# A change to a kernel

A Trainium2 kernel in Tile for eight cores. Each change is traced through the code before it is run; then its result is given, and at the end why.

## The inputs

From the reference program:

~~~python
D_MODEL = 2048
BATCH = 1
SEQ = 128
DEPTH = 1
DEC_BATCH = 1
DEC_SEQ = 256
PAST_LEN = 128
GRID_W = 64
HEAD_DIM = 128
D_MIX = D_MODEL
D_ATTN = D_MIX // 2
D_CONV = D_MIX - D_ATTN
N_HEADS = D_ATTN // HEAD_DIM
N_KV_HEADS = 2
GQA_GROUP = N_HEADS // N_KV_HEADS
D_KV = N_KV_HEADS * HEAD_DIM
CONV_WIDTH = 3
N_EXPERTS = 16
EC_CAPACITY_FACTOR = 2
D_FF_EXPERT = D_MODEL // 2
Q_BLOCK = 128
ROPE_THETA = 10000.0
RMS_EPS = 1e-6
D_IN_PROJ = D_ATTN + 2 * D_KV + 3 * D_CONV
N_MOD = 6
kernel_name = "hybrid_attn_shortconv_ec_moe_dit_step"
_drawn_inputs = setup_float32
def setup_float32(seed: int = 0) -> dict:
    key = jax.random.key(0)
    ks = jax.random.split(key, 24)
    f32 = jnp.float32
    nrm = lambda k, shape, s: jax.random.normal(k, shape, f32) * s
    d_in_s = D_MODEL ** -0.5
    return {
        "x_prompt": nrm(ks[0], (BATCH, SEQ, D_MODEL), 1.0),
        "x_sample": nrm(ks[1], (DEC_BATCH, DEC_SEQ, D_MODEL), 1.0),
        "cache_k": nrm(ks[2], (DEC_BATCH, DEPTH, PAST_LEN, N_KV_HEADS, HEAD_DIM), 1.0),
        "cache_v": nrm(ks[3], (DEC_BATCH, DEPTH, PAST_LEN, N_KV_HEADS, HEAD_DIM), 1.0),
        "c": nrm(ks[4], (DEC_BATCH, D_MODEL), 1.0),
        "c_ctx": nrm(ks[5], (D_MODEL,), 1.0),
        "w_ada": nrm(ks[6], (DEPTH, D_MODEL, N_MOD * D_MODEL), 0.5 * d_in_s),
        "b_ada": nrm(ks[7], (DEPTH, N_MOD * D_MODEL), 0.02),
        "g_norm1": 1.0 + nrm(ks[8], (DEPTH, D_MODEL), 0.02),
        "w_in": nrm(ks[9], (DEPTH, D_MODEL, D_IN_PROJ), d_in_s),
        "g_q": 1.0 + nrm(ks[10], (DEPTH, HEAD_DIM), 0.02),
        "g_k": 1.0 + nrm(ks[11], (DEPTH, HEAD_DIM), 0.02),
        "conv_w": nrm(ks[12], (DEPTH, CONV_WIDTH, D_CONV), CONV_WIDTH ** -0.5),
        "g_attn_out": 1.0 + nrm(ks[13], (DEPTH, D_ATTN), 0.02),
        "g_conv_out": 1.0 + nrm(ks[14], (DEPTH, D_CONV), 0.02),
        "w_out": nrm(ks[15], (DEPTH, D_MIX, D_MODEL), D_MIX ** -0.5),
        "g_norm2": 1.0 + nrm(ks[16], (DEPTH, D_MODEL), 0.02),
        "w_router": nrm(ks[17], (DEPTH, D_MODEL, N_EXPERTS), d_in_s),
        "w_gate": nrm(ks[18], (DEPTH, N_EXPERTS, D_MODEL, D_FF_EXPERT), d_in_s),
        "w_up": nrm(ks[19], (DEPTH, N_EXPERTS, D_MODEL, D_FF_EXPERT), d_in_s),
        "w_down": nrm(ks[20], (DEPTH, N_EXPERTS, D_FF_EXPERT, D_MODEL), D_FF_EXPERT ** -0.5),
    }
def setup_float32(seed=0):
    import zlib
    import numpy as np
    out = dict(_drawn_inputs(seed))
    spreads = {}
    factors = {'g_norm1': 2.997, 'g_q': 8.0, 'g_attn_out': 8.0, 'g_conv_out': 8.0, 'g_norm2': 8.0}
    for name, (base, spread) in spreads.items():
        noise = np.random.default_rng([zlib.crc32(name.encode()), seed]).standard_normal(out[name].shape)
        drawn = base * np.exp(spread * noise) if base else spread * noise
        out[name] = __import__('jax').numpy.asarray(drawn.astype(out[name].dtype))
    for name, factor in factors.items():
        out[name] = (out[name] * factor).astype(out[name].dtype)
    return out
def setup_inputs():
    return {k: jnp.asarray(v).astype(jnp.bfloat16) for k, v in setup_float32(0).items()}
~~~

## The kernel

This version passes the check below. Parts that the changes do not touch are left out, as marked.

~~~python
import numpy as np
import ml_dtypes
from contextlib import ExitStack, nullcontext
from concourse import mybir
import concourse.bass as bass
from concourse.replica_groups import get_cc_xor_peer_info
BF = mybir.dt.bfloat16
F32 = mybir.dt.float32
F16 = mybir.dt.float16
ALU = mybir.AluOpType
ACTF = mybir.ActivationFunctionType
AX = mybir.AxisListType
ALL = ("core_a", "core_b", "hbm")
GROUPS = [list(range(8))]
EPS = 1e-6
def input_shard_spec():
    return {
        "g_norm2": (None, ALL),
        "w_out": (None, None, ALL),
        "w_router": (None, ALL, None),
        "w_gate": (None, ALL, None, None),
        "w_up": (None, ALL, None, None),
        "w_down": (None, ALL, None, None),
    }
def _tables():
# ... lines 26 to 28 left out
    for d in range(128):
        if d % 64 < 32:
            bf[d + 32, 160 + d] = -1.0
        else:
            bf[d - 32, 160 + d] = 1.0
    fc = np.zeros((128, 2, 64), np.float32)
# ... lines 35 to 41 left out
    for r in range(8):
        rl[r, :, 0] = r < 4
        rl[r, :, 1] = r >= 4
        kv = (r // 2) if r < 4 else 0
        rl[r, :, 2] = kv == 0
        rl[r, :, 3] = kv == 1
    return bf.astype(ml_dtypes.bfloat16), fc.reshape(128, 128), rl
def kernel(tc, ins, outs):
    nc = tc.nc
    V, S, G, T, D = nc.vector, nc.scalar, nc.gpsimd, nc.tensor, nc.sync
# ... lines 52 to 55 left out
    SYNC = mybir.DependencyInfo(mybir.DependencyClass.Sync, mybir.DependencyReason.DATA)
    with ExitStack() as es:
        P1 = es.enter_context(tc.sbuf_pool(name="p1", bufs=1))
        W = es.enter_context(tc.sbuf_pool(name="w", bufs=15))
        B12 = es.enter_context(tc.sbuf_pool(name="b12", bufs=2))
        PS = es.enter_context(tc.psum_pool(name="ps", bufs=2))
        def big(name):
            return PS.tile([128, 1024], F32, name=name, tag="big", bufs=2)
        def sm(name, shape=None, dt=F32):
            return PS.tile(shape or [128, 512], dt, name=name, tag="sm", bufs=4)
        def f3(name, shape=None, dt=F32):
            return P1.tile(shape or [128, 2, 384], dt, name=name, tag="f3", bufs=7)
        def k1(name, shape, dt=F32):
            return P1.tile(shape, dt, name=name, tag="k1", bufs=6)
        def o15(name, shape=None, dt=F32):
            return P1.tile(shape or [128, 384], dt, name=name, tag="o15", bufs=8)
        bulk = []
        DEPTH = 4
        def bulk_dma(out, in_, depth=DEPTH):
            i = D.dma_start(out=out, in_=in_)
            if len(bulk) >= depth:
                tc.add_manual_dep(i.ins, bulk[-depth].ins.name, SYNC, reason="pace")
            bulk.append(i)
            return i
        rows = P1.tile([128, 128], BF, name="rows")
        V.memset(rows[64:128, :], 0.0)
        tb = P1.tile([128, 288], BF, name="tb")
        S.dma_start(out=tb[:], in_=bf_d[:])
        S.dma_start(out=rows[0:16, :], in_=ins["c_ctx"].rearrange("(k p) -> k p", p=128))
        S.dma_start(out=rows[16:32, :], in_=ins["c"].rearrange("o (k p) -> (o k) p", p=128))
        S.preload_act_table_set("natural_log_exp_and_others")
        x_sb = B12.tile([128, 3, 2048], BF, name="x_sb", tag="b12")
        for t, src in enumerate((ins["x_prompt"][0], ins["x_sample"][0, 0:128, :], ins["x_sample"][0, 128:256, :])):
            for h in range(0, 2048, 1024):
                bulk_dma(x_sb[:, t, h : h + 1024], src[:, h : h + 1024])
        pid = D.partition_id()
        pidg = G.partition_id()
# ... lines 93 to 114 left out
        role = P1.tile([128, 8], F32, name="role")
        G.dma_start(out=role[:], in_=rl_d[bass.ds(pidg, 1), :, :].rearrange("o p f -> (o p) f"))
        fcc = o15("fcc", [128, 2, 64])
        G.dma_start(out=fcc[:].rearrange("p a b -> p (a b)"), in_=fc_d[:])
        fc = f3("fc", [128, 640])
        ident = tb[:, 0:128]
        iot = tb[:, 128:160]
        cs = fc[:, 0:512].rearrange("p (a b) -> p a b", a=2)
        rotT = fc[:, 512:640]
        cs4 = fc[:, 0:512].rearrange("p (a i j) -> p a i j", a=2, i=4)
        for lo, src in ((0, fcc[0:64, :, 0:4].unsqueeze(3)), (64, fcc[64:128].unsqueeze(2))):
            G.tensor_copy(cs4[lo : lo + 64], src.to_broadcast([64, 2, 4, 64]))
        G.tensor_copy(rotT, tb[:, 160:288])
        wav = ins["w_ada"][0].rearrange("(k p) c -> p k c", p=128)
        def load_cols(src, off, name):
            t = W.tile([128, 16, 256], BF, name=name, tag="w")
            for h in range(4):
                bulk_dma(t[:, 4 * h : 4 * h + 4, :], src[:, 4 * h : 4 * h + 4, bass.ds(off, 256)])
            return t
        wa = {}
        for j in (0, 1):
# ... lines 136 to 146 left out
        ck = P1.tile([128, 2, 128], BF, name="ck")
        D.dma_start(out=ck[:], in_=ins["cache_k"][0, 0])
        cv = P1.tile([128, 2, 128], BF, name="cv")
        D.dma_start(out=cv[:], in_=ins["cache_v"][0, 0])
        wr = P1.tile([128, 2, 16], BF, name="wr")
        D.dma_start(out=wr[:], in_=ins["w_router"][0].rearrange("(b p) e -> p b e", p=128))
# ... lines 153 to 156 left out
        wo = W.tile([128, 16, 256], BF, name="wo", tag="w")
# ... lines 158 to 162 left out
        for e in range(2):
            for nm, dst, src in (("g", wg, ins["w_gate"]), ("u", wu, ins["w_up"])):
                v = src[0, e].rearrange("(k p) f -> p k f", p=128)
                for c in range(4):
                    t = W.tile([128, 4, 1024], BF, name=f"w{nm}{e}{c}", tag="w")
                    for h in range(4):
                        bulk_dma(t[:, h, :], v[:, 4 * c + h, :])
                    dst[e, c] = t
        for q in (3, 2, 1, 0):
            for e in range(2):
                wd[e, q] = W.tile([128, 8, 512], BF, name=f"wd{e}{q}", tag="w")
            v = [ins["w_down"][0, e].rearrange("(k p) f -> p k f", p=128) for e in range(2)]
            if q >= 2:
                for e in range(2):
                    for h in range(4):
                        bulk_dma(wd[e, q][:, 2 * h : 2 * h + 2, :], v[e][:, 2 * h : 2 * h + 2, q * 512 : q * 512 + 512])
            else:
                for a in (256, 0):
                    for e in range(2):
# ... lines 182 to 187 left out
        with tc.manual_schedule(engines={T.engine}):
            ones = P1.tile([128, 512], BF, name="ones")
            V.memset(ones[:], 1.0)
            onesf = P1.tile([128, 256], F32, name="onesf")
            V.memset(onesf[:], 1.0)
            epsc = P1.tile([128, 1], F32, name="epsc")
            V.memset(epsc[:], EPS)
            SC = 128 ** -0.5
            lsc = P1.tile([128, 1], F32, name="lsc")
            V.memset(lsc[:], float(np.log(SC)))
            ident16 = P1.tile([128, 128], F16, name="ident16")
            V.tensor_copy(ident16[:], ident)
            identf = P1.tile([128, 128], F32, name="identf")
            V.tensor_copy(identf[:], ident)
            affp = P1.tile([128, 2, 64], F32, name="affp")
            V.memset(affp[:], -1.0)
            hx = []
            for e in range(2):
                h_ = P1.tile([128, 8, 64], BF, name=f"hx{e}")
                V.memset(h_[:], 0.0)
                hx.append(h_)
            ss2 = P1.tile([128, 4], F32, name="ss2")
            V.memset(ss2[:], 0.0)
            def rstd_of(out, in_, n, bias=0.0):
                S.activation(out, in_, ACTF.Ln, bias=epsc[:], scale=1.0 / n)
                return S.activation(out, out, ACTF.Exp, scale=-0.5, bias=bias)
            def warm(n):
                ps = sm("warm")
                for i in range(n):
                    T.matmul(ps[:], lhsT=ones[:, 0:128], rhs=ones[:], start=True, stop=True)
            def mod_mm(ps, n, j):
                for b in range(2):
                    for k in range(16):
                        T.matmul(
                            ps[:, n + 2 * b : n + 2 * b + 2],
                            lhsT=wa[j][:, k, b * 128 : b * 128 + 128],
                            rhs=silT[:, k, :],
                            start=(k == 0),
                            stop=(k == 15),
                        )
            def mod_cols(js, name, ps=None, done=0):
# ... lines 229 to 233 left out
                sb = P1.tile([128, m, 2, 2], F32, name=name)
# ... lines 235 to 239 left out
                )
                return sb
            ss1 = P1.tile([128, 2, 3], F32, name="ss1")
            r1 = P1.tile([128, 3], F32, name="r1")
            xT = B12.tile([128, 16, 384], F16, name="xT", tag="b12")
            vdep, sdep = None, None
            for t in range(3):
                for hh in range(2):
                    xh = x_sb[:, t, hh * 1024 : hh * 1024 + 1024]
                    dep = (sdep, vdep)[hh]
                    with tc.issue_after(dep.ins) if dep is not None else nullcontext():
                        if hh == 1:
                            junk = big("xjunk1")
                            V.scalar_tensor_tensor(
                                junk[:], xh, 1.0, xh, ALU.mult, ALU.mult, accum_out=ss1[:, hh, t : t + 1]
                            )
                        else:
                            junk = f3("xjunk", [128, 1024], BF)
                            sqi = S.activation(junk[:], xh, ACTF.Square, accum_out=ss1[:, hh, t : t + 1])
                            if t == 0:
                                sq0 = sqi
                if t == 0:
                    ctp = sm("ctp", [128, 128], BF)
                    T.transpose(ctp[:, 0:32], rows[0:32, :], ident[0:32, 0:32])
                    cnd = P1.tile([128, 2, 16], F32, name="cnd")
                    cndf = cnd[:].rearrange("p a b -> p (a b)")
                    V.tensor_copy(cndf, ctp[:, 0:32])
                    sg = P1.tile([128, 32], F32, name="sg")
# ... lines 268 to 271 left out
                    silT = P1.tile([128, 16, 2], F16, name="silT")
# ... lines 273 to 275 left out
                rd = P1.tile([128, 128], F16, name="rd", tag="rd", bufs=2)
# ... lines 277 to 285 left out
                for h in range(4):
# ... lines 287 to 297 left out
                    if h % 2 == 0:
                        V.tensor_copy(o, tp[:].rearrange("p (k n) -> p k n", k=4))
                    else:
                        S.copy(o, tp[:].rearrange("p (k n) -> p k n", k=4))
            rtp = sm("rtp", [128, 128], BF)
            T.transpose(rtp[:], rows[:, :], ident)
            cols = P1.tile([128, 128], F32, name="cols")
# ... lines 305 to 314 left out
            mods = P1.tile([128, 8, 8], F32, name="mods")
            with tc.collective(replica_groups=GROUPS, shared_outs=[mods[:]], sems=1, stream="e1") as cc:
                inc = cc.remote_dma_broadcast_einops(
                    mods[:], mod1[:].rearrange("p m b c -> p (m b c)"), remote_sem=cc.sems[0], repeat="R p f -> S p R f"
                )
                cc.wait_inc(cc.sems[0], inc, acquire=[mods[:]])
            warm(5)
            modv = mods[:].rearrange("p r (m b c) -> p r m b c", m=2, b=2)
            A1 = P1.tile([128, 8, 2, 2], F32, name="A1")
# ... lines 324 to 332 left out
            hT = B12.tile([128, 16, 384], F16, name="hT", tag="b12")
            n = 0
            for k in range(16):
                r, b = k // 2, k % 2
                for c, sl in ((0, slice(0, 128)), (1, slice(128, 384))):
                    sc_, sh_ = A1[:, r, b, c : c + 1], modv[:, r, 0, b, c : c + 1]
                    e = "VSVGVSVG"[n % 8] if n >= 4 else "VSVS"[n]
                    if e == "S":
                        S.activation(hT[:, k, sl], xT[:, k, sl], ACTF.Identity, bias=sh_, scale=sc_)
                    else:
                        last_h = (V if e == "V" else G).tensor_scalar(hT[:, k, sl], xT[:, k, sl], sc_, sh_, ALU.mult, ALU.add)
                    if e == "V":
                        last_v = last_h
# ... lines 346 to 349 left out
            def proj_start():
                ps = big("pj")
                return ps[:].rearrange("p (b n) -> p b n", b=2)
            def proj_blk(pv, s, b):
                for k in range(16):
                    T.matmul(
                        pv[:, b, 0:384],
                        lhsT=wi[s][:, k, b * 128 : b * 128 + 128],
                        rhs=hT[:, k, :],
                        start=(k == 0),
                        stop=(k == 15),
                    )
            def norm_sq(sqin, nm):
                sq = o15(nm + "sq", [128, 384], BF)
                S.activation(sq[:], sqin, ACTF.Square)
                return sq
            def norm_rope(src, sq, f, nm, bias):
                ssp = sm("ssp")
                T.matmul(ssp[:, 0:384], lhsT=ones[:, 0:128], rhs=sq[:], start=True, stop=True)
                rp = sm("rp")
                T.matmul(rp[:, 0:256], lhsT=rotT, rhs=src[:, 128:384], start=True, stop=True)
                rs = o15(nm + "rs")
                rstd_of(rs[:], ssp[:, 0:384], 128, bias)
                rt = o15(nm + "rt", [128, 256])
                G.tensor_tensor(src[:, 128:384], src[:, 128:384], cs[:, 0], ALU.mult)
                V.tensor_tensor(rt[:], rp[:, 0:256], cs[:, 1], ALU.mult)
                V.tensor_tensor(src[:, 128:384], src[:, 128:384], rt[:], ALU.add)
                V.tensor_tensor(f, src[:], rs[:], ALU.mult)
            pk = proj_start()
            proj_blk(pk, 1, 0)
# ... lines 380 to 382 left out
            V.scalar_tensor_tensor(kr[:], pk[:, 1, 0:384], m1, kr[:], ALU.mult, ALU.add)
            kraw = f3("kraw")
            S.copy(kraw[:], pk[:, :, 0:384])
            kpr = P1.tile([128, 2, 128], F32, name="kpr")
# ... lines 387 to 392 left out
            kf = P1.tile([128, 384], F16, name="kf")
            norm_rope(ku, ksq, kf[:], "k", 0.0)
            qraw = f3("qraw")
            qf = o15("qf", [128, 2, 384], F16)
            def q_blk(b):
                u = o15(f"qu{b}")
                sq = norm_sq(pq[:, b, 0:384], f"q{b}")
                V.tensor_scalar_mul(u[:], pq[:, b, 0:384], gqc)
                S.activation(qraw[:, b, :], pq[:, b, 0:384], ACTF.Copy, scale=role[:, 1:2])
                return u, sq
            proj_blk(pq, 0, 1)
            u0 = q_blk(0)
# ... lines 405 to 412 left out
            with tc.issue_after(last_v.ins):
                def pick(out, a, b_, shape, nm):
                    tmp = P1.tile(shape, F32, name=nm, tag="pk", bufs=4)
                    V.tensor_scalar_mul(tmp[:], a, m0)
                    V.scalar_tensor_tensor(out, b_, m1, tmp[:], ALU.mult, ALU.add)
                vsel = P1.tile([128, 4, 128], BF, name="vsel")
                pick(vsel[:, 3, :], cv[:, 0, :], cv[:, 1, :], [128, 128], "vtmp2")
                kcs = P1.tile([128, 128], BF, name="kcs")
# ... lines 421 to 423 left out
                kc = P1.tile([128, 128], BF, name="kc")
                V.tensor_copy(kc[:], kcp[:])
            tp_ = f3("tpad", [128, 2, 392])
            G.memset(tp_[:], 0.0)
            V.tensor_mul(tp_[:, :, 1:129], kraw[:, :, 0:128], pv_[:, :, 0:128])
            V.tensor_mul(tp_[:, :, 131:387], kraw[:, :, 128:384], pv_[:, :, 128:384])
            mx = P1.tile([128, 6], F32, name="mx")
            sme = P1.tile([128, 6], F32, name="sme")
# ... lines 432 to 434 left out
            for h, t in units:
                n = 128 if t == 0 else 384
                if h == 1 and t == 1:
                    spb = big("spb")
                sp = sm("sp") if h == 0 or t == 0 else spb[:, (t - 1) * 512 : t * 512]
                if t == 0:
                    T.matmul(sp[:, 0:128], lhsT=qf[:, h, 0:128], rhs=kf[:, 0:128], start=True, stop=True)
                else:
                    q = qf[:, h, t * 128 : t * 128 + 128]
                    T.matmul(sp[:, 0:256], lhsT=q, rhs=kf[:, 128:384], start=True, stop=True)
# ... lines 445 to 459 left out
            vout = P1.tile([128, 2, 128], BF, name="vout")
# ... lines 461 to 466 left out
            S.copy(xoT[:].rearrange("p b n -> p (b n)"), xop[:].rearrange("p b t n -> p (b t n)"))
            cacc = f3("cacc", [128, 2, 388])
            conv = f3("conv")
            for b in range(2):
                S.activation(cacc[:, b, 0:386], tp_[:, b, 0:386], ACTF.Copy, scale=cwc[:, 0, b : b + 1])
# ... lines 472 to 477 left out
            with tc.issue_after(last_v.ins):
                gsel = P1.tile([128, 2], F32, name="gsel")
                V.tensor_scalar_mul(gsel[:], gat, role[:, 0:1])
                V.scalar_tensor_tensor(gsel[:], gcv, role[:, 1:2], gsel[:], ALU.mult, ALU.add)
            def send_mix(h):
                with tc.collective(replica_groups=GROUPS, shared_outs=[mixa[:, h]], sems=1, stream=f"e2{h}") as cc:
                    inc = cc.remote_dma_broadcast_einops(
                        mixa[:, h], mixs[:, h, :], remote_sem=cc.sems[0], repeat="R p f -> S p R f"
                    )
                    cc.wait_inc(cc.sems[0], inc, acquire=[mixa[:, h]])
            mraw = f3("mraw")
            mixs = o15("mixs", [128, 2, 384], BF)
            msq = o15("msq", [128, 2, 384], BF)
            mixa = B12.tile([128, 2, 8, 384], BF, name="mixa", tag="b12")
            for h in range(2):
                pts = P1.tile([128, 4, 256], F16, name=f"pt{h}", tag="pt", bufs=2)
                for t in (1, 2, 0):
                    tp = sm("ptp_ps", [128, 3, 128], F16)
                    pe = pes[h, t]
                    if t == 0:
                        T.transpose(tp[:, 0, :], pe[:, 0:128], ident16[:])
                        S.copy(pts[:, 3, 0:128], tp[:, 0, :])
                    else:
                        for c in range(3):
                            T.transpose(tp[:, c, :], pe[:, c * 128 : c * 128 + 128], ident16[:])
                        (S.copy if t == 1 else V.tensor_copy)(pts[:, 0:3, (t - 1) * 128 : t * 128], tp[:])
                ap_ = sm("ap")
                for c in range(3):
# ... lines 506 to 523 left out
            ssa = P1.tile([128, 8, 4], F32, name="ssa")
            with tc.collective(replica_groups=GROUPS, shared_outs=[ssa[:]], sems=1, stream="e2s") as cc:
                inc = cc.remote_dma_broadcast_einops(ssa[:], ss2[:], remote_sem=cc.sems[0], repeat="R p f -> S p R f")
                cc.wait_inc(cc.sems[0], inc, acquire=[ssa[:]])
            send_mix(1)
            mod2 = mod_cols((3, 4), "mod2")
            g1c = mod_cols((2,), "g1c")
            Gc = P1.tile([128, 2, 2], F32, name="Gc")
# ... lines 532 to 534 left out
            wrf = P1.tile([128, 2, 16], F32, name="wrf")
            with tc.issue_after(last_g.ins):
                G.tensor_copy(wrf[:], wr[:])
            wrG = P1.tile([128, 2, 2, 16], F32, name="wrG")
# ... lines 539 to 541 left out
            s3 = P1.tile([128, 53], F32, name="s3")
            G.memset(s3[:, 51:53], 0.0)
            sa = P1.tile([128, 2, 3], F32, name="sa")
# ... lines 545 to 547 left out
            ra = P1.tile([128, 2, 3], F32, name="ra")
# ... lines 549 to 551 left out
            def wout(b, g, h):
                for r in range(4 * g, 4 * g + 4):
                    T.matmul(
                        pw[b][g][:, 0:384],
                        lhsT=wo[:, 2 * r + h, b * 128 : b * 128 + 128],
                        rhs=mixa[:, h, r, :],
                        start=(h == 0 and r % 4 == 0),
                        stop=(h == 1 and r % 4 == 3),
                    )
# ... lines 561 to 573 left out
            for g in range(2):
                S.copy(rg[g][:], rb[:, g * 512 : g * 512 + 384])
            x1T = f3("x1T")
            sqx = o15("sqx", [128, 2, 384], BF)
            for b in range(2):
# ... lines 579 to 586 left out
                    V.scalar_tensor_tensor(
                        x1T[:, b, sl], ta[:, sl], g1c[:, 0, b, c : c + 1], xoT[:, b, sl], ALU.mult, ALU.add
                    )
                S.activation(sqx[:, b, :], x1T[:, b, :], ACTF.Square)
            oh = B12.tile([128, 3, 8, 2, 2, 32], F16, name="oh", tag="b12")
            G.memset(oh[:], 0.0)
            sh_ps = sm("shp")
            for b in range(2):
                T.matmul(sh_ps[0:16, 0:2], lhsT=wrf[:, b, :], rhs=mod2[:, 0, b, :], start=(b == 0), stop=(b == 1))
            V.tensor_copy(s3[0:16, 51:53], sh_ps[0:16, 0:2])
            s3a = P1.tile([128, 51], F32, name="s3a")
            for b in range(2):
                lg = sm("lg")
                for t in range(3):
                    c = 0 if t == 0 else 1
                    T.matmul(
                        lg[:, t * 17 : t * 17 + 16],
                        lhsT=x1T[:, b, t * 128 : t * 128 + 128],
                        rhs=wrG[:, b, c, :],
                        start=True,
                        stop=True,
                    )
                for t in range(3):
                    T.matmul(
                        lg[:, t * 17 + 16 : t * 17 + 17],
                        lhsT=sqx[:, b, t * 128 : t * 128 + 128],
                        rhs=ones[:, 0:1],
                        start=True,
                        stop=True,
                    )
                if b == 0:
                    V.tensor_copy(s3a[:], lg[:, 0:51])
                else:
                    V.tensor_tensor(s3[:, 0:51], lg[:, 0:51], s3a[:], ALU.add)
            r3 = f3("r3", [128, 8, 53])
            with tc.collective(replica_groups=GROUPS, shared_outs=[r3[:]], sems=1, stream="e3") as cc:
                inc = cc.remote_dma_broadcast_einops(r3[:], s3[:], remote_sem=cc.sems[0], repeat="R p f -> S p R f")
                cc.wait_inc(cc.sems[0], inc, acquire=[r3[:]])
            g2c = mod_cols((5,), "g2c")
            x1 = P1.tile([128, 3, 256], F32, name="x1")
            for t in range(3):
                xp1 = sm("x1p")
                for b in range(2):
                    T.transpose(xp1[:, b * 128 : b * 128 + 128], x1T[:, b, t * 128 : t * 128 + 128], identf[:])
                S.copy(x1[:, t, :], xp1[:, 0:256])
            l3 = P1.tile([128, 53], F32, name="l3")
            V.tensor_reduce(l3[:], r3[:].rearrange("p r f -> p f r"), AX.X, ALU.add)
            shs = sm("shs")
            for c in range(2):
                T.matmul(
                    shs[:, c * 16 : c * 16 + 16],
                    lhsT=l3[0:16, 51 + c : 52 + c].to_broadcast([16, 128]),
                    rhs=identf[0:16, 0:16],
                    start=True,
                    stop=True,
                )
            l3v = l3[:, 0:51].rearrange("p (t f) -> p t f", t=3)
            r2 = P1.tile([128, 3], F32, name="r2")
            rstd_of(r2[:], l3v[:, :, 16], 2048)
            x1n = o15("x1n", [128, 3, 256], F16)
            aff = P1.tile([128, 3, 16], F32, name="aff")
            for t in range(3):
                c = 0 if t == 0 else 1
                V.scalar_tensor_tensor(
                    aff[:, t, :], l3v[:, t, 0:16], r2[:, t : t + 1], shs[:, c * 16 : c * 16 + 16], ALU.mult, ALU.add
                )
            am = P1.tile([128, 3], F32, name="am")
            V.tensor_reduce(am[:], aff[:], AX.X, ALU.max)
            V.tensor_tensor(aff[:], aff[:], am[:].unsqueeze(2).to_broadcast([128, 3, 16]), ALU.subtract)
            ex = S.activation(aff[:], aff[:], ACTF.Exp)
            with tc.issue_after(ex.ins):
                for t in range(3):
                    S.mul(x1n[:, t, :], x1[:, t, :], r2[:, t : t + 1])
            V.tensor_reduce(am[:], aff[:], AX.X, ALU.add)
            V.reciprocal(am[:], am[:])
            V.tensor_tensor(
                affp[:, 0, :].rearrange("p (a e) -> p a e", a=2)[:, :, 0:16],
                aff[:, 0:2, :],
                am[:, 0:2].unsqueeze(2).to_broadcast([128, 2, 16]),
                ALU.mult,
            )
            V.tensor_scalar_mul(affp[:, 1, 32:48], aff[:, 2, :], am[:, 2:3])
            aps = sm("aps")
            for i in range(2):
                T.transpose(aps[0:64, i * 128 : i * 128 + 128], affp[:, i, :], identf[:])
            wk = [k1(f"wk{i}", [64, 256]) for i in range(2)]
            m8 = P1.tile([64, 4, 8], F32, name="m8")
            V.max(out=m8[:, 0, :], in_=aps[0:64, 0:256])
            V.match_replace(out=wk[0][:], in_to_replace=m8[:, 0, :], in_values=aps[0:64, 0:256], imm_value=-2.0)
            V.max(out=m8[:, 1, :], in_=wk[0][:])
            V.match_replace(out=wk[1][:], in_to_replace=m8[:, 1, :], in_values=wk[0][:], imm_value=-2.0)
            for i in (2, 3):
                a, b_ = wk[(i + 1) % 2], wk[i % 2]
                V.max(out=m8[32:48, i, :], in_=a[32:48, :])
                V.match_replace(
                    out=b_[32:48, :], in_to_replace=m8[32:48, i, :], in_values=a[32:48, :], imm_value=-2.0
                )
            msk = k1("msk", [64, 256])
            V.tensor_scalar(msk[:], wk[1][:], -2.0, None, ALU.is_equal)
            V.tensor_tensor_scan(wk[0][:], onesf[0:64, :], msk[:], 0.0, ALU.mult, ALU.add)
            V.tensor_tensor(wk[0][:], wk[0][:], msk[:], ALU.mult)
            warm(12)
            slp = sm("slp")
            for i in range(2):
                T.transpose(slp[:, i * 64 : i * 64 + 64], wk[0][:, i * 128 : i * 128 + 128], identf[0:64, 0:64])
            rk = P1.tile([128, 3, 16], BF, name="rk")
            V.tensor_copy(rk[:, 0:2, :], slp[:, 0:64].rearrange("p (a e) -> p a e", a=2)[:, :, 0:16])
            V.tensor_copy(rk[:, 2, :], slp[:, 96:112])
            for t in (1, 2, 0):
                n = 16 if t == 0 else 32
                V.tensor_tensor(
                    oh[:, t, :, int(t == 0), :, 0:n],
                    rk[:, t, :].rearrange("p (r e) -> p r e", e=2).unsqueeze(3).to_broadcast([128, 8, 2, n]),
                    iot[:, 0:n].unsqueeze(1).unsqueeze(1).to_broadcast([128, 8, 2, n]),
                    ALU.is_equal,
                )
            xs = f3("xs", [128, 8, 2, 2, 48], F16)
            for b in range(2):
                xp = big("xp")
                for t in (1, 2):
                    T.matmul(
                        xp[:, 0:512],
                        lhsT=x1n[:, t, b * 128 : b * 128 + 128],
                        rhs=oh[:, t, :, 0].rearrange("p r e s -> p r (e s)"),
                        start=(t == 1),
                        stop=(t == 2),
                    )
                T.matmul(
                    xp[:, 512:768], lhsT=x1n[:, 0, b * 128 : b * 128 + 128], rhs=oh[:, 0, :, 1, :, 0:16], start=True, stop=True
                )
                o32 = xs[:, :, b, :, 0:32]
                o16 = xs[:, :, b, :, 32:48]
                i32 = xp[:, 0:512].rearrange("p (s e n) -> p s e n", s=8, e=2)
                i16 = xp[:, 512:768].rearrange("p (s e n) -> p s e n", s=8, e=2)
                if b == 0:
                    V.tensor_scalar(o32, i32, Gc[:, b, 1:2], mod2[:, 0, b, 1:2], ALU.mult, ALU.add)
                    V.tensor_scalar(o16, i16, Gc[:, b, 0:1], mod2[:, 0, b, 0:1], ALU.mult, ALU.add)
                else:
                    S.activation(o32, i32, ACTF.Identity, bias=mod2[:, 0, b, 1:2], scale=Gc[:, b, 1:2])
                    S.activation(o16, i16, ACTF.Identity, bias=mod2[:, 0, b, 0:1], scale=Gc[:, b, 0:1])
            xr = f3("xr", [128, 8, 2, 2, 48], F16)
            with tc.collective(replica_groups=GROUPS, shared_outs=[xr[:]], sems=1, stream="e5") as cc:
                inc = cc.remote_dma_broadcast_einops(
                    xr[:].rearrange("p r b e n -> p r (b e n)"),
                    xs[:].rearrange("p s b e n -> p s (b e n)"),
                    remote_sem=cc.sems[0],
                    rearrange="R p S f -> S p R f",
                )
                cc.wait_inc(cc.sems[0], inc, acquire=[xr[:]])
            stys = B12.tile([128, 6144], BF, name="stys", tag="b12")
            affv = [affp[:, 0, 0:16], affp[:, 0, 32:48], affp[:, 1, 32:48]]
            st = stys[:, 0:3072].bitcast(F16).rearrange("p (r n) -> p r n", r=8)
            for t in range(3):
                og = oh[:, t, :, int(t == 0)]
                V.tensor_tensor(
                    og,
                    og,
                    affv[t].rearrange("p (r e) -> p r e", e=2).unsqueeze(3).to_broadcast([128, 8, 2, 32]),
                    ALU.mult,
                )
                tp = sm("stp", [128, 8, 128], F16)
                for r in range(8):
                    T.transpose(
                        tp[:, r, :],
                        oh[:, t, r].rearrange("p k e s -> p (k e s)"),
                        ident16[:],
                    )
                S.copy(st[:, :, t * 128 : t * 128 + 128], tp[:])
            ys = stys[:, 3072:5120]
            for e in range(2):
                res = [sm(f"pgu{i}") for i in range(2)]
                for i, w in enumerate((wg, wu)):
                    first = True
                    for c in range(4):
                        for kk in range(4):
                            k = 4 * c + kk
                            for f in range(8):
                                T.matmul(
                                    res[i][:, f * 48 : f * 48 + 48],
                                    lhsT=w[e, c][:, kk, f * 128 : f * 128 + 128],
                                    rhs=xr[:, k // 2, k % 2, e, :],
                                    start=first,
                                    stop=(k == 15),
                                    skip_group_check=True,
                                )
                                first = False
                    if i == 0:
                        sgm = o15("sgm")
                        S.activation(sgm[:], res[0][:, 0:384], ACTF.Exp, scale=-1.0)
                        V.tensor_scalar_add(sgm[:], sgm[:], 1.0)
                        V.reciprocal(sgm[:], sgm[:])
                        V.tensor_tensor(sgm[:], sgm[:], res[0][:, 0:384], ALU.mult)
                V.tensor_tensor(
                    hx[e][:, :, 0:48],
                    sgm[:].rearrange("p (f n) -> p f n", f=8),
                    res[1][:, 0:384].rearrange("p (f n) -> p f n", f=8),
                    ALU.mult,
                )
            ev = B12.tile([128, 8, 3, 256], BF, name="ev", tag="b12")
            G.memset(ev[:], 0.0)
            evb = f3("evb", [128, 2, 3, 256], BF)
            G.memset(evb[:], 0.0)
            yra = W.tile([128, 8, 256], BF, name="yra", tag="w")
            yrb = W.tile([128, 8, 256], BF, name="yrb", tag="w")
            G.memset(yrb[:], 0.0)
            G.memset(yra[:], 0.0)
            ysb = o15("ysb", [128, 768], BF)
            def down(dst, q, a, w):
                for f in range(8):
                    for e in range(2):
                        for kd in range(2):
                            o = kd * 64 + e * 32
                            T.matmul(
                                dst[o : o + 32, 0:w],
                                lhsT=hx[e][:, f, kd * 32 : kd * 32 + 32],
                                rhs=wd[e, q][:, f, a : a + w],
                                start=(f == 0),
                                stop=(f == 7),
                                skip_group_check=True,
                            )
            def evac(dst, src, w):
                V.tensor_copy(dst[:, 0 : w // 2], src[:, 0 : w // 2])
                S.copy(dst[:, w // 2 : w], src[:, w // 2 : w])
            def combine(yr, name):
                fn = o15(name, [128, 3, 256], BF)
                cps = [sm(f"cp{t}") for t in range(3)]
                for r, ts in [(r, (1, 0)) for r in range(8)] + [(r, (2,)) for r in range(8)]:
                    for t in ts:
                        h = 64 if t == 0 else 0
                        T.matmul(
                            cps[t][:, 0:256],
                            lhsT=st[h : h + 64, r, t * 128 : t * 128 + 128],
                            rhs=yr[h : h + 64, r, :],
                            start=(r == 0),
                            stop=(r == 7),
                        )
                for t in (1, 0, 2):
                    tmp = k1("ftmp", [128, 256])
                    V.tensor_tensor(tmp[:], cps[t][:, 0:256], g2b[:, 0 if t == 0 else 1, :], ALU.mult)
                    (G if t == 0 else V).tensor_tensor(fn[:, t, :], tmp[:], x1[:, t, :], ALU.add)
                return fn
            ya = [sm("yp3"), sm("yp2")]
            down(ya[0][:], 3, 0, 512)
            evac(ys[:, 1536:2048], ya[0][:], 512)
            sqp = o15("sqp", [128, 2, 128], BF)
            S.activation(sqp[:], kpr[:], ACTF.Square)
            spp = sm("spp")
            T.matmul(spp[:, 0:256], lhsT=ones[:, 0:128], rhs=sqp[:].rearrange("p b n -> p (b n)"), start=True, stop=True)
            rsp = o15("rsp", [128, 2, 128])
            rstd_of(rsp[:].rearrange("p b n -> p (b n)"), spp[:, 0:256], 128)
            kn = o15("kn", [128, 2, 128])
            for b in range(2):
                V.scalar_tensor_tensor(kn[:, b, :], kpr[:, b, :], gkc, rsp[:, b, :], ALU.mult, ALU.mult)
            kp = sm("kp")
            for b in range(2):
                T.transpose(kp[:, b * 128 : b * 128 + 128], kn[:, b, :], identf[:])
            kout = k1("kout", [128, 2, 128], BF)
            V.tensor_copy(kout[:].rearrange("p b n -> p (b n)"), kp[:, 0:256])
            g2b = P1.tile([128, 2, 256], F32, name="g2b", tag="pt", bufs=2)
            gps = sm("gps")
            for c in range(2):
                for b in range(2):
                    dg = P1.tile([128, 128], F32, name="dg2", tag="pk", bufs=4)
                    V.tensor_scalar_mul(dg[:], identf[:], g2c[:, 0, b, c : c + 1])
                    T.matmul(
                        gps[:, c * 256 + b * 128 : c * 256 + b * 128 + 128],
                        lhsT=onesf[:, 0:128],
                        rhs=dg[:],
                        start=True,
                        stop=True,
                    )
            S.copy(g2b[:].rearrange("p c n -> p (c n)"), gps[:])
            down(ya[1][:], 2, 0, 512)
            evac(ys[:, 1024:1536], ya[1][:], 512)
            with tc.collective(
                replica_groups=GROUPS, shared_outs=[yra[:], yrb[:], ev[:], evb[:]], sems=4, stream="e6"
            ) as cc:
                sya, syb, sea, seb = cc.sems
                def peers(arm):
                    r = arm.logical % 8
                    base = arm.logical - r
                    def info(src, dst):
                        return get_cc_xor_peer_info(base + src, src ^ dst, node_id_4=arm.node_id_4)
                    def send(out, in_, sem, dst):
                        p = info(r, dst)
                        cc.remote_dma(
                            out,
                            in_,
                            remote_sem=sem,
                            pid=p.peer_pid,
                            routing_id=p.peer_routing_id,
                            dma_engine_mask=p.peer_dma_mask,
                        )
                    def total(srcs, dst):
                        return sum(bin(info(i, dst).peer_dma_mask).count("1") for i in srcs)
                    return r, send, total
                y3 = big("y3")
                down(y3[:], 1, 256, 256)
                evac(ys[:, 768:1024], y3[:, 0:256], 256)
                warm(3)
                for arm in tc.SwitchCoreId([mybir.EngineType.Pool]):
                    r, send, total = peers(arm)
                    for d in (7, 6, 5, 4, 3):
                        send(yra[:, r, :], ys[:, d * 256 : d * 256 + 256], sya, d)
                    if r >= 3:
                        cc.wait_inc(sya, total(range(8), r), acquire=[yra[:]])
                y2 = big("y2")
                down(y2[:], 1, 0, 256)
                evac(ysb[:, 512:768], y2[:, 0:256], 256)
                warm(3)
                fina = combine(yra, "fina")
                y1 = big("y1")
                down(y1[:], 0, 256, 256)
                evac(ysb[:, 256:512], y1[:, 0:256], 256)
                y0 = big("y0")
                down(y0[:], 0, 0, 256)
                evac(ysb[:, 0:256], y0[:, 0:256], 256)
                D.dma_start(out=outs[2][0, 0], in_=kout[:])
                D.dma_start(out=outs[3][0, 0], in_=vout[:])
                warm(9)
                for arm in tc.SwitchCoreId([mybir.EngineType.Pool]):
                    r, send, total = peers(arm)
                    for d in (2, 1, 0):
                        if r >= 3 and d == 1:
                            send(ev[:, r], fina[:], sea, 0)
                        send(yrb[:, r, :], ysb[:, d * 256 : d * 256 + 256], syb, d)
                    if r == 0:
                        cc.wait_inc(sea, total(range(3, 8), 0), acquire=[ev[:]])
                    if r < 3:
                        cc.wait_inc(syb, total(range(8), r), acquire=[yrb[:]])
                finb = combine(yrb, "finb")
                for arm in tc.SwitchCoreId([mybir.EngineType.Pool]):
                    r, send, total = peers(arm)
                    if r in (1, 2):
                        send(evb[:, r - 1], finb[:], seb, 0)
                    if r == 0:
                        cc.wait_inc(seb, total((1, 2), 0), acquire=[evb[:]])
            dst = [outs[0][0], outs[1][0, 0:128, :], outs[1][0, 128:256, :]]
            for t in range(3):
                D.dma_start(out=dst[t][:, 768:2048], in_=ev[:, 3:8, t, :])
            for t in (1, 0, 2):
                S.dma_start(out=dst[t][:, 0:256], in_=finb[:, t, :])
            for t in range(3):
                D.dma_start(out=dst[t][:, 256:768], in_=evb[:, :, t, :])
~~~

## The check

Each version is built for the chip and then run in the instruction-level simulator with its race detector on. The run must end, and the outputs must be finite and agree with the reference within bounds. A version can fail by a data race, a semaphore race, a deadlock, NaN or inf, wrong values, a read of memory that it has not written, or a refusal by the build. The simulator fills memory that was never written with NaN and refuses most reads of bytes that still belong to an earlier tile. Tile gives a tile its slot at its first write; tiles of one tag take their slots in the order in which the code first writes them, while other ready work may be reordered; a deadlock over slots is found when the kernel is built. The race detector takes semaphore waits and drains, with what follows from them, as order. Queue order serves between TensorE's matmuls and transposes, except in the row-tile case below; on another engine it does not order a compute instruction's write after an earlier compute instruction's read, whatever the distance. It also counts as data races, when nothing orders them, two engines on one PSUM bank and 32-partition quadrant, reads included; two matmuls from different row tiles of one tiling mode into one bank and quadrant; and two Pool instructions in which different Q7 cores both read or both write the same 16 partitions, the cores being counted from each operand's start partition. A wait on an engine's compute instruction covers its earlier compute instructions. Most reads of SBUF or PSUM bytes last written under another tensor's name are refused, padding included.

## Change 1, to the kernel above

~~~diff
--- before.py
+++ after.py
@@ -805,6 +805,9 @@
                                 skip_group_check=True,
                             )
             def evac(dst, src, w):
+                if w == 256:
+                    V.tensor_copy(dst, src)
+                    return
                 V.tensor_copy(dst[:, 0 : w // 2], src[:, 0 : w // 2])
                 S.copy(dst[:, w // 2 : w], src[:, w // 2 : w])
             def combine(yr, name):
@@ -859,9 +862,9 @@
             down(ya[1][:], 2, 0, 512)
             evac(ys[:, 1024:1536], ya[1][:], 512)
             with tc.collective(
-                replica_groups=GROUPS, shared_outs=[yra[:], yrb[:], ev[:], evb[:]], sems=4, stream="e6"
+                replica_groups=GROUPS, shared_outs=[yra[:], yrb[:], ev[:], evb[:]], sems=5, stream="e6"
             ) as cc:
-                sya, syb, sea, seb = cc.sems
+                sya, syb, sea, seb, sec = cc.sems
                 def peers(arm):
                     r = arm.logical % 8
                     base = arm.logical - r
@@ -918,13 +921,17 @@
                 for arm in tc.SwitchCoreId([mybir.EngineType.Pool]):
                     r, send, total = peers(arm)
                     if r in (1, 2):
-                        send(evb[:, r - 1], finb[:], seb, 0)
+                        send(evb[:, r - 1, 0:2, :], finb[:, 0:2, :], seb, 0)
+                        send(evb[:, r - 1, 2, :], finb[:, 2, :], sec, 0)
                     if r == 0:
-                        cc.wait_inc(seb, total((1, 2), 0), acquire=[evb[:]])
+                        cc.wait_inc(seb, total((1, 2), 0), acquire=[evb[:, :, 0:2, :]])
+                        cc.wait_inc(sec, total((1, 2), 0), acquire=[evb[:, :, 2, :]])
             dst = [outs[0][0], outs[1][0, 0:128, :], outs[1][0, 128:256, :]]
             for t in range(3):
                 D.dma_start(out=dst[t][:, 768:2048], in_=ev[:, 3:8, t, :])
             for t in (1, 0, 2):
                 S.dma_start(out=dst[t][:, 0:256], in_=finb[:, t, :])
             for t in range(3):
-                D.dma_start(out=dst[t][:, 256:768], in_=evb[:, :, t, :])
+                (S if t == 1 else D).dma_start(
+                    out=dst[t][:, 256:768], in_=evb[:, :, t, :]
+                )
~~~

### Trace

1. The hunks in order.
   - Hunk 1: `evac` gains a branch for `w == 256`. One `V.tensor_copy(dst, src)` replaces a V half and an S half. It touches `ys[:, 768:1024]`, the three 256-column slices of `ysb`, and the PSUM tiles y3, y2, y1, y0 of tag "big".
   - Hunk 2: `sems=5`, and the unpack gains `sec`.
   - Hunk 3: cores 1 and 2 send `finb` in two pieces into `evb` on core 0, t 0 and 1 on `seb`, t 2 on `sec`. Core 0 waits twice with two partial acquires.
   - Hunk 4 (same diff block): the output DMA of `evb` for t == 1 moves from the SP queue to the ACT queue.

2. Shapes in the `evac` branch. The calls are `evac(ys[:, 768:1024], y3[:, 0:256], 256)`, then `ysb[:, 512:768]` from `y2[:, 0:256]`, `ysb[:, 256:512]` from `y1[:, 0:256]`, and `ysb[:, 0:256]` from `y0[:, 0:256]`. Each argument is already an access pattern exactly 256 wide, so a bare `dst` and `src` cover the same elements as the two halves did. The two calls with w = 512 keep the split path. The early `return` skips nothing else. VectorE takes one PSUM input (fp32) and writes bf16 in SBUF, which is legal.

3. Does any byte lose its writer? Old columns 128:256 of each piece came from S and now come from V. For y3 this covers ys columns 768 to 1023, and d = 3 sends `ys[:, 768:1024]`. For d = 7 the range 1792:2048 comes from `evac(ys[:, 1536:2048], ...)`, unchanged. For ysb, d = 2, 1, 0 read 512:768, 256:512 and 0:256, all written by V. Rows of y3: `down` writes o = 0, 32, 64, 96, so all 128 partitions are written.

4. PSUM order around the branch. "big" has bufs=2 and each slot is 4 KiB, two banks. y3 and y2 take the two slots in some order; y1 reuses the older one and must follow its only reader, the V copy. Previously it followed V and S readers on one bank. The tracked read is the same region with one engine fewer, so the bank-sharing pair disappears. No new V against S access on a bank arises. `y0` likewise follows the reader of the slot it takes. TensorE is held to program order by `manual_schedule`: y2's matmuls, `warm(3)`, `combine(yra)`, y1's matmuls. The V copy for y3 needs only y3's matmuls, so nothing circular is made.

5. Does the removal of S copies take away an order that something relied on? The sends sit in Pool arms after the evac in program order and read `ys` and `ysb`. Their dependency is on the tile's writers, now V alone. `S.copy` in the w = 512 calls still writes ys[:, 1280:1536] and ys[:, 1792:2048], and those stay tracked. No wait was attached by hand to the removed copies; `issue_after` is not used here. That closes it.

6. Semaphores. `cc.sems` has five members and five names are unpacked. `sya`, `syb`, `sea`, `seb` keep their positions. The kernel's printed collectives ask for one each and this one for five, so one more is small growth.

7. Could a wait be met by other increments? On core 0, `seb` receives one transfer from core 1 and one from core 2: `send(evb[:, r - 1, 0:2, :], finb[:, 0:2, :], seb, 0)`. `sec` receives one from each: `send(evb[:, r - 1, 2, :], finb[:, 2, :], sec, 0)`. Each wait is for `total((1, 2), 0)`, the sum over i = 1, 2 of the set bits in `info(i, 0).peer_dma_mask`. That is one transfer per source per semaphore. With m1 and m2 bits the target is m1 + m2, reached only when every engine of both transfers has reported. Had both pieces gone on `seb` against one `total`, the first wait could have passed early; the separate `sec` avoids that. No other send in this collective names either semaphore, so a mixed count within it is excluded.

8. Does the increment depend on the shape sent? The sends of `ys` pieces are [128, 256] and count `total(range(8), r)`; the sends of `fina` are [128, 3, 256] and count `total(range(3, 8), 0)`. Both use the popcount, so the count is a property of the mask. The new shapes [128, 2, 256] and [128, 256] have the same 128 outer partitions, a multiple of any mask size up to 16 that is a power of two. The mask's exact size is not printed, but sender and waiter read the same function `info`.

9. Layout of the two pieces. A row of evb is 2 x 768 = 1536 elements. For r = 1, piece one lands at 0:512 and piece two at 512:768. For r = 2, at 768:1280 and 1280:1536. The sources are finb 0:512 and 512:768. Together the pieces equal the old send, with no overlap, and the destination stays in the right partition because dim 0 steps one row. Dtypes are BF on both sides, so there is no cast.

10. Are the sources complete before the sends? `combine` writes `fn[:, 1, :]` by V, `fn[:, 0, :]` by G, `fn[:, 2, :]` by V. Piece one reads t 0 and 1, piece two reads t 2. Both sends lie in an arm traced after `finb = combine(yrb, "finb")`, so all three writers are earlier accesses. The read of a G result by a Pool-issued DMA is the same tracked dependency. On core 1, G then sends piece one and piece two; they write disjoint bytes on core 0, so their mutual order is immaterial.

11. The remote write against core 0's `G.memset(evb[:], 0.0)`: `shared_outs` still lists `evb[:]` whole, so readiness covers both pieces. Narrowing the acquires does not narrow the region offered.

12. Suspicion: do the narrowed acquires leave bytes unacquired? The first covers t = 0, 1 for both rows, the second t = 2 for both rows. Their union is all 3 t by 2 rows, hence all 1536 elements. The reads are `evb[:, :, t, :]`: t = 0 and 1 fall in the first acquire, t = 2 in the second. Every read meets an acquire that names its bytes. The waits are both on Pool in one arm, `seb` first; both senders issue both pieces unconditionally, so the second wait ends too. Whether the builder admits an acquire of a strided part of a shared out is not printed; `acquire=[mixa[:, h]]` matches its shared out exactly and does not settle it. This stays a small open risk.

13. The move to the ACT queue. S issues finb's output for t = 1, 0, 2 and then evb t = 1; D issues ev for three t, evb t = 0 and t = 2. The evb DMA on S has its own dependency on the Pool acquire, as D had; before the change S had none on evb. The engine is HWDGE-capable and the copy is plain bf16. The DMA skill page says issue on one queue does not order completion, so disjointness must carry it: dst[1] columns are 0:256, 256:768 and 768:2048, which do not overlap. No later S compute waits behind it, so there is no deadlock.

14. On cores 1 to 7 `evb` is read by these output DMAs as memset zeros, for t = 1 also from S. The writer is G, a cross-engine dependency on the tile. Rows for all t were written by the full memset, so no NaN arises. Whichever core's output is compared, the values for that core are as before.

15. Weighing. No fault was followed to a failure. The riskiest new access is S's read of `evb[:, :, 1, :]` on core 0. It is closed by `cc.wait_inc(seb, total((1, 2), 0), acquire=[evb[:, :, 0:2, :]])` with `sec` kept apart. The remaining doubt is the builder's handling of partial acquires, whose failure would be a refusal or a race. The forecast is a pass.

Verdict before the run: it passes the check (chance of passing: 87 in 100).

### Result

The version passed the check.

## Why change 1 passed

A near version was refused by the build:

~~~text
AssertionError: expected contiguous dims after the partition dim: ap=[[1536, 128], [512, 2], [1, 256]]
~~~

From that version to this one:

~~~diff
--- before.py
+++ after.py
@@ -785,5 +785,5 @@
             ev = B12.tile([128, 8, 3, 256], BF, name="ev", tag="b12")
             G.memset(ev[:], 0.0)
-            evb = f3("evb", [128, 3, 2, 256], BF)
+            evb = f3("evb", [128, 2, 3, 256], BF)
             G.memset(evb[:], 0.0)
             yra = W.tile([128, 8, 256], BF, name="yra", tag="w")
@@ -922,9 +922,9 @@
                     r, send, total = peers(arm)
                     if r in (1, 2):
-                        send(evb[:, 0:2, r - 1, :], finb[:, 0:2, :], seb, 0)
-                        send(evb[:, 2, r - 1, :], finb[:, 2, :], sec, 0)
+                        send(evb[:, r - 1, 0:2, :], finb[:, 0:2, :], seb, 0)
+                        send(evb[:, r - 1, 2, :], finb[:, 2, :], sec, 0)
                     if r == 0:
-                        cc.wait_inc(seb, total((1, 2), 0), acquire=[evb[:, 0:2]])
-                        cc.wait_inc(sec, total((1, 2), 0), acquire=[evb[:, 2]])
+                        cc.wait_inc(seb, total((1, 2), 0), acquire=[evb[:, :, 0:2, :]])
+                        cc.wait_inc(sec, total((1, 2), 0), acquire=[evb[:, :, 2, :]])
             dst = [outs[0][0], outs[1][0, 0:128, :], outs[1][0, 128:256, :]]
             for t in range(3):
@@ -934,4 +934,4 @@
             for t in range(3):
                 (S if t == 1 else D).dma_start(
-                    out=dst[t][:, 256:768], in_=evb[:, t].rearrange("p r c -> p (r c)")
-                )
+                    out=dst[t][:, 256:768], in_=evb[:, :, t, :]
+                )
~~~

The place that could most easily have broken is the two-block send into `evb`. In the near version `evb` was `[128, 3, 2, 256]`, so `evb[:, 0:2, r - 1, :]` steps 2 x 256 = 512 elements between its two blocks of 256. That is exactly the refused pattern, `[[1536, 128], [512, 2], [1, 256]]`. The message's rule decides: after the partition dim this operand must be contiguous.

Here `evb` is `[128, 2, 3, 256]`, and `send(evb[:, r - 1, 0:2, :], finb[:, 0:2, :], seb, 0)` steps 256 between blocks of 256, one run of 512 elements. The second piece, `evb[:, r - 1, 2, :]`, is one run of 256, and both `finb` slices are single runs.

Completion holds by the code. `seb` and `sec` each receive one transfer from core 1 and one from core 2, matching `total((1, 2), 0)`. The two acquires cover all 2 x 3 blocks, so every later read of `evb` on core 0 waits for the count of its piece. `cc.wait_inc` itself executes nothing here; it ties those readers to the count. The strided acquires `evb[:, :, 0:2, :]` and `evb[:, :, 2, :]` were accepted by the build.

On a chip. No chip run of this version is shown, and a pass in the simulator leaves that open.

The trace in hindsight. The forecast was right. Steps 7, 9 and 12 carried it: one semaphore per piece, the ranges 0:512 and 512:768 (768:1280 and 1280:1536 for r = 2), and acquires that together cover `evb`. Step 9 had the numbers that make each piece one run but never tested contiguity, the requirement that refused the near version. Step 12 is false in "The waits are both on Pool in one arm": `cc.wait_inc` by default executes nothing and holds no engine; later accesses to the acquired bytes wait. Step 13's "Pool acquire" repeats that error: the DMA on S waits for the count itself. Step 3 is also off in one range: the columns of y3 that passed from S to V are ys 896 to 1023, since V already wrote 768 to 895; its conclusion stands. Step 8 left the mask size open as unprinted; equal popcounts on both sides suffice. The pass settles step 12's doubt, that a partial, strided acquire might be refused or leave a race.

To carry over. When a `remote_dma` is split into pieces, write out step and count of each SBUF operand after the partition dim and confirm a single contiguous run; then confirm that each piece has its own count, or that the wait is for the total of all the pieces on its semaphore, and that the acquires together cover every byte read.
